# A change to a kernel

A Trainium2 kernel in raw Bass. Each change is traced through the code before it is run; then its result is given, and at the end why.

## The inputs

From the reference program:

~~~python
D_MODEL = 1024
BATCH = 1
SEQ = 128
DEPTH = 4
DEC_BATCH = 1
DEC_SEQ = 256
PAST_LEN = 128
GRID_W = 64
N_MIXERS = 3
N_ATTN_LAYERS = (DEPTH + 2) // 3
N_POOL_LAYERS = (DEPTH + 1) // 3
N_RET_LAYERS = DEPTH // 3
HEAD_DIM = 128
N_HEADS = D_MODEL // HEAD_DIM
N_KV_HEADS = 2
Q_BLOCK = 128
ROPE_THETA = 10000.0
POOL_WINDOWS = (2, 4, 8, 16)
POOL_GROUP = D_MODEL // 4
RET_HEADS = 8
RET_DK = D_MODEL // RET_HEADS
RET_DV = 2 * RET_DK
RET_CHUNK = 128
N_GROUPS = 4
EXPERTS_PER_GROUP = 4
N_EXPERTS = N_GROUPS * EXPERTS_PER_GROUP
D_EXPERT = 256
TOP_K_IN_GROUP = 2
EPS = 1e-6
kernel_name = 'hybrid_diffusion_trunk_step'
~~~

The reference program's inputs, by name, type and shape:

~~~text
x_prompt: float32 [1, 128, 1024]
x_sample: float32 [1, 256, 1024]
cache_k: float32 [1, 2, 128, 2, 128]
cache_v: float32 [1, 2, 128, 2, 128]
state_ret: float32 [1, 1, 2, 8, 128, 256]
c: float32 [1, 1024]
c_ctx: float32 [1024]
norm1: float32 [4, 1024]
norm2: float32 [4, 1024]
w_ada: float32 [4, 1024, 6144]
b_ada: float32 [4, 6144]
attn_w_qkv: float32 [2, 1024, 1536]
attn_q_norm: float32 [2, 128]
attn_k_norm: float32 [2, 128]
attn_w_o: float32 [2, 1024, 1024]
pool_w: float32 [1, 4, 256, 256]
pool_scale: float32 [1, 1024]
ret_w_in: float32 [1, 1024, 6144]
ret_decay_logit: float32 [1, 2, 8]
ret_norm: float32 [1, 2048]
ret_w_out: float32 [1, 2048, 1024]
moe_w_router_g: float32 [4, 1024, 4]
moe_b_router_g: float32 [4, 4]
moe_w_router_e: float32 [4, 1024, 16]
moe_b_router_e: float32 [4, 16]
moe_w_gate: float32 [4, 16, 1024, 256]
moe_w_up: float32 [4, 16, 1024, 256]
moe_w_down: float32 [4, 16, 256, 1024]
norm_f: float32 [1024]
~~~

## The kernel

This version passes the check below. Parts that the changes do not touch are left out, as marked.

~~~python
from contextlib import ExitStack
import numpy as np
D = 1024
KD = D // 128
SEQ, DEC, PAST = 128, 256, 128
TILES = (SEQ + DEC) // 128
T = TILES * 128
COND = (0, 1, 1)
DEPTH = 4
HEADS, KV, HD = 8, 2, 128
NQKV = (HEADS + 2 * KV) * HD
NQK = HEADS + KV
RH, RK, RV = 8, 128, 256
GROUPS, PER = 4, 4
EXPERTS = GROUPS * PER
FE = 256
CAP = 64
SLOTS = 2 * CAP
# ... lines 19 to 24 left out
EPS = 1e-6
# ... lines 26 to 31 left out
def shape_constants():
    p = np.arange(128, dtype=np.float32)
    ident = np.eye(128, dtype=np.float32)
# ... lines 35 to 50 left out
    scale = np.float32(RK ** -0.5)
# ... lines 52 to 59 left out
    rope = np.stack([np.stack([cos, cos], 2), np.stack([-sin, sin], 2)], 1).reshape(2, 128, 2 * 128)
    rope = np.ascontiguousarray(rope.transpose(1, 0, 2))
# ... lines 62 to 67 left out
def build_trunk(nc, A, O, depth=DEPTH):
    import concourse.bass as bass
    from concourse import mybir
    F, R, I32 = mybir.dt.float32, mybir.dt.float32r, mybir.dt.int32
    ALU, ACT, AX = mybir.AluOpType, mybir.ActivationFunctionType, mybir.AxisListType
    ds = bass.ds
    PE, V, S, G = nc.tensor, nc.vector, nc.scalar, nc.gpsimd
    size = lambda shape: 4 * int(np.prod(shape))
# ... lines 76 to 81 left out
    def keep(name, shape, dt=F):
        return place(name, shape, dt)[0]
# ... lines 84 to 90 left out
    gate_bc = keep("gate_bc", [2, D])
    tmp_at = top[0]
    tmp = keep("residual_term", [2, 512])
    mraw = keep("ada_raw", [DEPTH, 48, 2])
    mods = keep("mods", [48, 2])
    kb = keep("const_base", [3 * 128 + 2 + 4 + QUADS - 1 + 64 + STEPS + EXPERTS * EXPERTS + UNITS + 2 * EXPERTS])
    vecs = keep("vector_rows", [3, 128])
    vT = keep("vectors", [96 + 192])
    cond32 = keep("cond_columns", [KD, 32])
    wr = keep("router_weights", [DEPTH, KD, 32])
# ... lines 101 to 107 stand in the diff
    unit_ids = keep("unit_experts", [DEPTH, UNITS], I32)
# ... lines 109 to 115 stand in the diff
    def region(*items, start=base):
        out, at = [], start
        for name, shape, *dt in items:
            t, at = place(name, shape, *(dt or [F]), at=at)
# ... lines 120 to 129 stand in the diff
    (oT, qT), _ = region(("oT", [HEADS, T]), ("qT", [HEADS, T]))
    (hp, win_a, win_b, icnt), _ = region(("h_padded", [KD, PW]), ("win_a", [2, PW]), ("win_b", [2, PW]),
                                         ("inv_count", [4, PW]), start=mix0)
    (uT,), dn_end = region(("pool_u", [KD, PW]), start=dn2_at)
    assert dn_end <= dn2_at + 2 * size([2, D])
    (yTo, rMT), dn_end = region(("yT_odd", [RH, T]), ("ret_mask", [RH, 128]), start=dn2_at)
# ... lines 136 to 147 stand in the diff
    assert dn_end <= dn_at + 2 * size([2, D])
    (yTe,), _ = region(("yT_even", [RH, T]))
    (hlo,), _ = region(("h_lo", [TILES, D], R))
# ... lines 151 to 158 stand in the diff
                                   start=mod_at)
    assert hg_end <= mod_at + size([4, D])
    (ofin,), _ = region(("y_final", [TILES, D]), start=mix0)
    y_rows = nc.dram_tensor("y_by_slot", (EXPERTS * CAP + UNITS * SUB, D), F, kind="Internal").ap()
    ident, tri, iota = kb[:, 0:128], kb[:, 128:256], kb[:, 256:384]
# ... lines 164 to 167 left out
    hpow, quad, at = kb[:, at:at + 32], kb[:, at + 32:at + 64], at + 64
# ... lines 169 to 173 left out
    ps = [nc.alloc_psum_tensor(f"bank{i}", [128, 512], F) for i in range(8)]
    sems = {}
    def sem(name):
        if name not in sems:
            sems[name] = nc.alloc_semaphore(name)
        return sems[name]
# ... lines 180 to 228 left out
    def atleast(eng, name, n):
        eng.wait_ge(sem(name), n + CREDIT.get(name, 0))
# ... lines 231 to 282 left out
        for half in range(2):
# ... lines 284 to 291 left out
    def _(sp):
# ... lines 293 to 326 left out
        for l in range(depth):
# ... lines 328 to 338 left out
            if l % 3 == 2:
# ... lines 340 to 353 left out
                sp.wait_ge(sem("ret_y"), RH)
# ... lines 355 to 415 left out
            sp.dma_start(dst, ofin[:, t, :]).then_inc(sem("stored"), 16)
        sp.wait_ge(sem("stored"), 16 * TILES)
# ... lines 418 to 429 stand in the diff
            last = PE.matmul(ps[bank][:, q * 128:(q + 1) * 128],
# ... lines 431 to 445 stand in the diff
        for kk in range(2):
# ... lines 447 to 482 left out
    def pe_attention(pe, l):
        f, a = first_panel["mix", l], l // 3
        def turn(heads, banks):
            for h in heads:
                b = ps[banks[h % len(banks)]]
                done = NQK * a + h
                if h - heads[0] >= len(banks):
                    pe.wait_ge(sem("qkT_sb"), done + 1 - len(banks))
                for t in range(TILES):
                    last = PE.transpose(b[:, t * 128:(t + 1) * 128], qkv[:, t, h * HD:(h + 1) * HD], ident)
                if h >= HEADS:
                    last = PE.transpose(b[:, 384:512], ckv[:, 0, (h - HEADS) * HD:(h - HEADS + 1) * HD], ident)
                last.then_inc(sem("qkT_ps"), 1)
# ... lines 496 to 499 left out
        pe.wait_ge(sem("hT_dve"), KD // 2 * (2 * l + 1))
        pe.wait_ge(sem("hT_act"), KD // 2 * (2 * l + 1))
        for i in range(3):
            panel_landed(pe, f + i)
            if i == 1 and l:
                pe.wait_ge(sem("gate_bc"), 4 * (2 * l + 1))
            if i == 2:
                pe.wait_ge(sem("qkv_sb"), 9 * a + 3)
            for t in range(TILES):
                pe_project(pe, f + i, t, KD, lambda k, t: hT[:, k, t * 128:(t + 1) * 128], (0, 4, 0)[i] + t)
                if l or i or t:
                    ada_turn(FIRST_ADA + 3 * i + t)
# ... lines 512 to 521 stand in the diff
        turn(range(0, HEADS), (4, 5, 6))
        if l == 0:
# ... lines 524 to 532 stand in the diff
        pe.wait_ge(sem("qk_ready"), 3 * TILES * (a + 1))
        turn(range(HEADS, NQK), (0, 1))
        pe.wait_ge(sem("qkT_sb"), NQK * (a + 1))
        def scores(h):
# ... lines 537 to 539 left out
            PE.matmul(ps[b0][:, 0:128], qT[:, h, 0:128], kT[:, g, 0:128], start=True, stop=True)
            PE.matmul(ps[b0][:, 128:512], qT[:, h, 128:256], kT[:, g, 128:512], start=True, stop=True)
# ... lines 542 to 589 left out
            pe_static_columns(pe, STATIC_ADA - 1)
# ... lines 591 to 598 stand in the diff
            for t in range(TILES):
# ... lines 600 to 606 left out
    def pe_retention(pe, l):
        f = first_panel["mix", l]
# ... lines 609 to 616 stand in the diff
                pe.wait_ge(sem(f"ada_landed{2 + j}"), 48 * (STATIC_ADA // 2) + 48 * h)
# ... lines 618 to 646 left out
        def mix(h):
# ... lines 648 to 674 left out
            PE.matmul(ps[5][:, 0:256], rqb[:, 1, :], rs0[:, 1, :], start=False, stop=True).then_inc(sem("ret_O_ps"), 1)
# ... lines 676 to 697 left out
        for half in range(2):
# ... lines 699 to 709 left out
    def pe_route(pe, l):
        n = 2 * l + 1
        pe.wait_ge(sem("hT_dve"), KD // 2 * (n + 1))
        pe.wait_ge(sem("hT_act"), KD // 2 * (n + 1))
        pe.wait_ge(sem("router_pad"), 1)
        pe.wait_ge(sem("router_landed"), 64 * DEPTH)
        for kk in range(2):
            for g in range(4):
# ... lines 718 to 728 stand in the diff
            PE.matmul(ps[2][:, t * 16:(t + 1) * 16], tri, asg[:, t, :], start=True, stop=t == 0)
            for u in range(t):
                PE.matmul(ps[2][:, t * 16:(t + 1) * 16], ones[:], asg[:, u, :], start=False, stop=u == t - 1)
# ... lines 732 to 738 stand in the diff
                last = PE.matmul(ps[half][:], Pm[:, j, t, :], part[:, t, half * 512:half * 512 + 512],
                                 start=t == 0 and n == 0, stop=t == TILES - 1 and n == 1)
        last.then_inc(sem(signal), 1)
    def pe_gathered_T(pe, signal):
        for k in range(KD):
            last = PE.transpose(ps[k // 4][:, (k % 4) * 128:(k % 4) * 128 + 128],
                                hgt[:].rearrange("p (c k) -> p k c", k=KD)[:, k, :], ident)
# ... lines 746 to 801 left out
        for half in range(2):
# ... lines 803 to 821 left out
        for half in range(2):
# ... lines 823 to 833 left out
    def _(pe):
        pe.wait_ge(sem("vec_landed"), 32)
        pe.wait_ge(sem("const_landed"), 16)
        for a in range(3):
            last = PE.transpose(ps[0][:, a * 96:(a + 1) * 96], vecs[0:96, a, :], ident[0:96, 0:96])
# ... lines 839 to 844 left out
        for l in range(depth):
# ... lines 846 to 859 stand in the diff
                pe_row(pe, l, q)
# ... lines 861 to 864 left out
        pe.wait_ge(sem("rstd"), TILES * (2 * depth + 1))
        for half in range(2):
# ... lines 867 to 878 left out
    def _(dve):
        step = Order(dve, "dve_step")
# ... lines 881 to 898 left out
        def ada_mod(l, idx, p, bank=4):
            atleast(dve, "ada_col", idx + 1)
# ... lines 901 to 916 stand in the diff
                    last = V.tensor_scalar(hT_out(l, sub, k, c), src, mod_col(1 + 3 * sub, k, c),
                                           mod_col(3 * sub, k, c), ALU.mult, ALU.add)
                last.then_inc(sem("hT_dve"), 1)
        def residual(l, order):
            b = prj_base[l] + (3 * TILES if l % 3 == 0 else 0)
            dve.wait_ge(sem("gate_bc"), 4 * (2 * l + 1))
            for m in range(2 * TILES):
# ... lines 924 to 929 left out
                V.tensor_tensor(tmp[:, m % 2, :], ps[3 * half + t][:], gate_bc[:, COND[t], half * 512:half * 512 + 512],
                                ALU.mult).then_inc(sem("mix_term"), 1)
        def attention(l):
# ... lines 933 to 937 left out
            for i, (h0, h1) in enumerate(((0, 4), (4, 8), (8, NQK))):
# ... lines 939 to 949 left out
                for t in range(TILES):
# ... lines 951 to 966 left out
                    V.tensor_tensor(qkv[:, t, o], qkv[:, t, o], ropet[:, o], ALU.add).then_inc(sem("qk_ready"), 1)
# ... lines 968 to 971 left out
            def maxima(h):
# ... lines 973 to 978 left out
                V.tensor_scalar(mx[:, 2 + h % 2, :], mx[:, h % 2, :], -float(HD) ** -0.5, None, ALU.mult).then_inc(sem("neg_max"), 1)
# ... lines 980 to 995 left out
        def pool(l):
            dve.wait_ge(sem("pool_pads"), 1)
            dve.wait_ge(sem("hT_dve"), KD // 2 * (2 * l + 1))
            dve.wait_ge(sem("hT_act"), KD // 2 * (2 * l + 1))
            dve.wait_ge(sem("count_landed"), 16)
            for g, win in enumerate(WINDOWS):
# ... lines 1002 to 1012 left out
                V.tensor_tensor(uT[:, 2 * g:2 * g + 2, PAD:PW - PAD], dst[:, :, PAD:PW - PAD],
                                hp[:, 2 * g:2 * g + 2, PAD:PW - PAD], ALU.subtract).then_inc(sem("pool_u"), 1)
                dve.wait_ge(sem("pool_u"), g + 1)
        def decay_tables():
# ... lines 1017 to 1033 left out
            for h in range(RH):
# ... lines 1035 to 1037 left out
                V.tensor_tensor(rMT[:, h, :], rMT[:, h, :], rof[:, h % 2, 0:128], ALU.add).then_inc(sem("mask_done"), 1)
        def retention(l):
            decay_tables()
            dve.wait_ge(sem("mask_exp"), 2 * RH + 1)
            dve.wait_ge(sem("mask_done"), RH)
            with dve.Fori(0, RH) as h:
                step.enter(h, 5)
                dve.wait_ge(sem("ret_qkv"), h + 1)
                V.tensor_copy(rqkv[:, 1, :], ps[1][:]).then_inc(sem("ret_in_sb"), 1)
# ... lines 1047 to 1052 left out
                V.tensor_copy(rqT[:], ps[5][:, 0:T]).then_inc(sem("ret_T_sb"), 1)
# ... lines 1054 to 1082 left out
                V.tensor_tensor(rof[:], rof[:], rg[:], ALU.mult).then_inc(sem("ret_y"), 1)
# ... lines 1084 to 1094 left out
        def route(l):
# ... lines 1096 to 1123 left out
            for t in range(TILES):
                last = V.tensor_tensor(asg[:, t, :].rearrange("p (g e) -> p g e", g=4),
# ... lines 1126 to 1135 stand in the diff
        counted, excl = rt[:, 480:544], rt[:, 544:560]
        def units(l):
# ... lines 1138 to 1151 left out
            step(V.tensor_scalar(ids, ids, -1.0, float(EXPERTS), ALU.mult, ALU.add))
            step(V.tensor_scalar(ids, ids, float(EXPERTS - 1), None, ALU.min))
# ... lines 1154 to 1158 left out
            step(V.tensor_tensor(uprod, b(excl), numbers, ALU.is_gt))
            step(V.tensor_tensor(ue[:], ue[:], uprod, ALU.subtract))
# ... lines 1161 to 1166 stand in the diff
            step(V.tensor_reduce(rank_u[:, t, :], uprod, AX.X, ALU.add))
            step(V.tensor_tensor(rank_u[:, t, :], rank_u[:, t, :], first, ALU.subtract))
# ... lines 1169 to 1178 left out
        def token_slots(l):
# ... lines 1180 to 1195 left out
            step(last)
            for i, oh in enumerate((oh1, oh2)):
# ... lines 1198 to 1213 stand in the diff
                last = V.tensor_tensor(Pm[:, j, t, :].rearrange("p (s c) -> p s c", s=units_n),
                                       iota[:, 0:width].unsqueeze(1).broadcast_to([128, units_n, width]),
# ... lines 1216 to 1237 left out
        def row(l, q):
# ... lines 1239 to 1244 left out
            V.tensor_tensor(act[:], ps[2][:, FE:2 * FE], silu[:], ALU.mult).then_inc(sem("row_act"), 1)
# ... lines 1246 to 1248 left out
        def more(n, p):
# ... lines 1250 to 1252 left out
            V.tensor_tensor(act[:], ps[2][:, FE:2 * FE], silu[:], ALU.mult).then_inc(sem("o_act"), 1)
        def combine(l):
            for t in range(TILES):
# ... lines 1256 to 1258 left out
                term = V.tensor_tensor(ytok[:, 1, t, :], ytok[:, 1, t, :], gate_bc[:, COND[t], :], ALU.mult)
# ... lines 1260 to 1264 left out
        dve.wait_ge(sem("vT_ps"), 1)
        V.memset(cond32[:], 0.0)
# ... lines 1267 to 1273 stand in the diff
                collect(0, 0, FIRST_ADA)
                finish_mods(0, (0, 1))
# ... lines 1276 to 1281 left out
            elif l % 3 == 1:
                pool(l)
            else:
                retention(l)
            residual(l, step)
# ... lines 1287 to 1296 stand in the diff
            units(l)
            shares(l)
            for q in range(ROWS):
# ... lines 1300 to 1302 left out
                elif q <= TILES:
                    unit_ranks(q - 1)
            more_quads(dve, more, passes, l)
            dve.wait_ge(sem("gate_bc"), 4 * (2 * l + 2))
# ... lines 1307 to 1313 stand in the diff
            for half in range(2):
                o = slice(half * 512, half * 512 + 512)
                last = V.scalar_tensor_tensor(ofin[:, t, o], x[:, t, o], rstd[:, t:t + 1], ps[4 + half][:], ALU.mult, ALU.mult)
            last.then_inc(sem("final_ready"), 1)
    @block.scalar
    def _(act_e):
        e = act_e
        step = Order(e, "act_step")
        def sum_squares(n):
# ... lines 1323 to 1348 stand in the diff
                for c, src in enumerate((ps[k % 4][:, 0:128], ps[k % 4][:, 128:T])):
# ... lines 1350 to 1366 stand in the diff
            S.activation(mpan[:], ps[bank][:, 0:ADA_N], ACT.Copy).then_inc(sem("ada_evac"), 1)
        def attention(l):
            a = l // 3
            e.dma_start(ckv[:, 0, :], A["cache_k"][0, a].rearrange("s h d -> s (h d)")).then_inc(sem("cache_landed"), 16)
            e.dma_start(ckv[:, 1, :], A["cache_v"][0, a].rearrange("s h d -> s (h d)")).then_inc(sem("cache_landed"), 16)
            e.dma_start(gqk[:, 0, :], A["attn_q_norm"][a:a + 1, :].broadcast_to([128, HD])).then_inc(sem("attn_landed"), 16)
            e.dma_start(gqk[:, 1, :], A["attn_k_norm"][a:a + 1, :].broadcast_to([128, HD])).then_inc(sem("attn_landed"), 16)
            e.dma_start(rope[:], A["k_rope"]).then_inc(sem("attn_landed"), 32)
            def panel_rows(i):
                for t in range(TILES):
                    e.wait_ge(sem("proj_done"), prj_base[l] + 3 * i + t + 1)
                    S.activation(qkv[:, t, i * 512:(i + 1) * 512], ps[(0, 4, 0)[i] + t][:], ACT.Copy).then_inc(sem("qkv_sb"), 1)
                    if l == 0:
# ... lines 1380 to 1388 stand in the diff
                    e.dma_start(y_rows[SLOTS * (ROWS + p):SLOTS * (ROWS + p + 1), :], tmp[:].rearrange("p a n -> p (a n)"))\
                        .then_inc(sem("zeros_stored"), 16)
# ... lines 1391 to 1398 stand in the diff
                if h < HEADS:
                    S.activation(qT[:, h, :], b[:, 0:T], ACT.Copy).then_inc(sem("qkT_sb"), 1)
                else:
                    S.activation(kT[:, h - HEADS, 0:128], b[:, 0:128], ACT.Copy)
                    S.activation(kT[:, h - HEADS, 128:256], b[:, 384:512], ACT.Copy)
                    S.activation(kT[:, h - HEADS, 256:512], b[:, 128:384], ACT.Copy).then_inc(sem("qkT_sb"), 1)
            e.dma_start(O["new_cache_k"][0, a].rearrange("s h d -> s (h d)"), qkv[:, 0, HEADS * HD:NQK * HD])\
                .then_inc(sem("cache_stored"), 16)
            e.dma_start(O["new_cache_v"][0, a].rearrange("s h d -> s (h d)"), qkv[:, 0, NQK * HD:])\
                .then_inc(sem("cache_stored"), 16)
            def soft(h):
# ... lines 1410 to 1414 left out
                for u, (src, lo, hi) in enumerate(units):
                    S.activation(prob[:, h % 2, lo:hi], src, ACT.Exp, bias=stat[:, 6 + 3 * (h % 2) + u:7 + 3 * (h % 2) + u],
                                 scale=float(HD) ** -0.5, accum_out=stat[:, 12 + 3 * (h % 2) + u:13 + 3 * (h % 2) + u])\
                        .then_inc(sem("prob"), 1)
            def probs_T(h):
# ... lines 1420 to 1423 left out
                S.activation(probT[:, h % 2, 0:512], ps[4][:], ACT.Copy).then_inc(sem("probT_sb"), 1)
                e.wait_ge(sem("probT_ps"), 2 * n + 2)
                S.activation(probT[:, h % 2, 512:896], ps[5][:, 0:384], ACT.Copy).then_inc(sem("probT_sb"), 1)
# ... lines 1427 to 1429 left out
            for h in range(HEADS):
# ... lines 1431 to 1439 left out
                S.activation(oT[:, h, :], ps[6][:, 0:T], ACT.Copy).then_inc(sem("oT_sb"), 1)
                if l == 0:
                    ada_copy(20 + 3 * h, 7)
            if l == 0:
                for idx in range(42, STATIC_ADA):
# ... lines 1445 to 1451 stand in the diff
            e.wait_ge(sem("decay_in"), 1)
            S.activation(rsm[:, 32:48], rsm[:, 16:32], ACT.Exp).then_inc(sem("decay_exp"), 1)
            e.wait_ge(sem("log_decay"), 1)
            lgc = lambda d, h: rsm[:, 96 + 8 * d + h:97 + 8 * d + h]
            for h in range(RH):
                if h >= 2:
                    e.wait_ge(sem("mask_done"), h - 1)
                S.activation(rMT[:, h, :], kret[:, 0:128], ACT.Exp, scale=lgc(0, h)).then_inc(sem("mask_exp"), 1)
                S.activation(rof[:, h % 2, 0:128], kret[:, 256:384], ACT.Exp, scale=lgc(1, h)).then_inc(sem("mask_exp"), 1)
# ... lines 1461 to 1464 left out
            S.activation(rsm[:, 128:144], rsm[:, 96:112], ACT.Exp, scale=128.0).then_inc(sem("mask_exp"), 1)
            st_in, st_out = A["state_ret"], O["new_state_ret"]
            e.wait_ge(sem("mask_done"), RH)
            with e.Fori(0, RH) as h:
                atleast(e, "ret_O_ps", h)
                e.dma_start(rs0[:], st_in[0, 0, :, ds(h, 1)].rearrange("a o k v -> k (a o) v")).then_inc(sem("state_in"), 16)
                e.wait_ge(sem("ret_qkv"), h + 1)
                for t in (0, 2):
                    S.activation(rqkv[:, t, :], ps[t][:], ACT.Copy).then_inc(sem("ret_in_sb"), 1)
                e.wait_ge(sem("ret_gate"), h + 1)
                S.activation(rg[:, 0:2, :], ps[3][:].rearrange("p (t v) -> p t v", t=2), ACT.Silu)
                S.activation(rg[:, 2, :], ps[4][:, 0:256], ACT.Silu).then_inc(sem("ret_gate_sb"), 1)
                e.wait_ge(sem("ret_T_ps"), h + 1)
                S.activation(rkT[:], ps[6][:, 0:T], ACT.Copy).then_inc(sem("ret_T_sb"), 1)
                e.wait_ge(sem("ret_U_ps"), h + 1)
                atleast(e, "state_stored", 16 * h)
                S.activation(rso[:], ps[5][:].rearrange("p (a v) -> p a v", a=2), ACT.Copy).then_inc(sem("ret_state_out"), 1)
                e.wait_ge(sem("ret_state_out"), h + 1)
                e.dma_start(st_out[0, 0, :, ds(h, 1)].rearrange("a o k v -> k (a o) v"), rso[:]).then_inc(sem("state_stored"), 16)
# ... lines 1484 to 1486 left out
                for c in range(2):
                    e.wait_ge(sem("ret_yT_ps"), 2 * h + c + 1)
                    S.activation((yTe, yTo)[c][:, ds(h, 1), :].rearrange("p o t -> p (o t)"), ps[6 - c][:, 0:T], ACT.Copy)\
                        .then_inc(sem("ret_yT_sb"), 1)
        def route(l):
# ... lines 1492 to 1501 stand in the diff
            n = ROWS * l + q
# ... lines 1503 to 1505 left out
            S.activation(hgt[:, 0:512], ps[0][:], ACT.Copy).then_inc(sem("row_hgt_act"), 1)
        def row_turned(l, q):
# ... lines 1508 to 1511 left out
            S.activation(hg[:, q % 2, 0:4, :], ps[0][:].rearrange("p (k s) -> p k s", k=4), ACT.Copy).then_inc(sem("row_hg_act"), 1)
        def row(l, q):
# ... lines 1514 to 1517 left out
            S.activation(silu[:], ps[2][:, 0:FE], ACT.Silu).then_inc(sem("row_silu"), 1)
# ... lines 1519 to 1523 left out
            S.activation(actT[:], ps[3][:, 0:256].rearrange("p (c s) -> p c s", c=2), ACT.Copy).then_inc(sem("row_actT_sb"), 1)
            if rows_of(l, q):
                e.wait_ge(sem(f"y_stored{par}"), 16 * rows_of(l, q))
            for half in range(2):
                e.wait_ge(sem("row_down"), 2 * n + half + 1)
                S.activation(ybuf[:, par, half * 512:half * 512 + 512], ps[6 + half][:], ACT.Copy).then_inc(sem("row_y"), 1)
# ... lines 1530 to 1532 left out
            e.dma_start(y_rows[SLOTS * q:SLOTS * q + SLOTS, :], ybuf[:, par, :]).then_inc(sem(f"y_stored{par}"), 16)
        def more(n, p):
            atleast(e, "o_gather", 2 * n + 2)
            S.activation(hgt[:, 0:512], ps[0][:], ACT.Copy)
            S.activation(hgt[:, 512:1024], ps[1][:], ACT.Copy).then_inc(sem("o_hgt"), 1)
            atleast(e, "o_hT", n + 1)
            S.activation(hg[:, 1, 0:4, :], ps[0][:].rearrange("p (k s) -> p k s", k=4), ACT.Copy)
            S.activation(hg[:, 1, 4:8, :], ps[1][:].rearrange("p (k s) -> p k s", k=4), ACT.Copy).then_inc(sem("o_hg"), 1)
            atleast(e, "o_gateup", n + 1)
            S.activation(silu[:], ps[2][:, 0:FE], ACT.Silu).then_inc(sem("o_silu"), 1)
            atleast(e, "o_actT", n + 1)
            S.activation(actT[:], ps[3][:, 0:256].rearrange("p (c s) -> p c s", c=2), ACT.Copy).then_inc(sem("o_actT_sb"), 1)
            atleast(e, "o_down", n + 1)
            S.activation(ybuf[:, 1, 0:512], ps[6][:], ACT.Copy)
            S.activation(ybuf[:, 1, 512:1024], ps[7][:], ACT.Copy).then_inc(sem("o_y"), 1)
            atleast(e, "o_y", n + 1)
            e.dma_start(y_rows[ds(SLOTS * ROWS + SLOTS * p, SLOTS), :], ybuf[:, 1, :]).then_inc(sem("o_stored"), 16)
            atleast(e, "o_stored", 16 * n + 16)
        def scale_rows(l):
            for t in range(TILES):
                e.wait_ge(sem(f"y_gathered{t}"), 32 * (l + 1))
                S.activation(ytok[:, 0, t, :], ytok[:, 0, t, :], ACT.Copy, scale=rt[:, 403 + t:404 + t]).then_inc(sem("y_scaled"), 1)
# ... lines 1555 to 1561 left out
        S.activation(cond32[:, :, 1], vT[:, 88:96], ACT.Silu).then_inc(sem("cond_ready"), 1)
# ... lines 1563 to 1568 left out
        for l in range(depth):
            norm(l, 0)
            if l:
                gate(2 * l)
            if l % 3 == 0:
# ... lines 1574 to 1582 stand in the diff
            row_gathered(l, 0)
# ... lines 1584 to 1593 left out
    def _(pool):
        for name, c in CREDIT.items():
# ... lines 1596 to 1603 stand in the diff
            pool.wait_ge(sem("y_stored0"), 16 * 5 * (l + 1))
            pool.wait_ge(sem("y_stored1"), 16 * 4 * (l + 1))
            for t in range(TILES):
                for a in range(2):
                    G.indirect_dma_start(ytok[:, a, t, :], None, y_rows[:],
                                         bass.IndirectOffsetOnAxis(slot_of_token[:, a, t:t + 1], 0)).then_inc(sem(f"y_gathered{t}"), 16)
            for t in range(TILES - 1):
                pool.wait_ge(sem("moe_term"), (TILES - 1) * l + t + 1)
                G.tensor_tensor(x[:, t, :], x[:, t, :], ytok[:, 1, t, :], ALU.add).then_inc(sem(f"moe_added{t}"), 1)
        G.memset(wr[:, :, :, 20:32], 0.0).then_inc(sem("router_pad"), 1)
        G.memset(tmp[:], 0.0).then_inc(sem("zeros"), 1)
        pool.wait_ge(sem("const_landed"), 16)
        for l in range(depth):
            a = l // 3
            inverse_root(2 * l)
            if l % 3 == 0:
                for i, (h0, h1) in enumerate(((0, 4), (4, 8), (8, NQK))):
                    pool.wait_ge(sem("qk_ms"), 3 * a + i + 1)
                    G.tensor_tensor(stat[:, 64 + 3 * h0:64 + 3 * h1], stat[:, 32 + 3 * h0:32 + 3 * h1],
                                    hpow[:, 0:3 * (h1 - h0)], ALU.pow).then_inc(sem("qk_rstd"), 1)
# ... lines 1624 to 1627 left out
            else:
                with pool.Fori(0, RH) as h:
                    pool.wait_ge(sem("ret_var"), h + 1)
                    G.tensor_tensor(rsm[:, 176:179], rsm[:, 172:175], hpow[:, 0:3], ALU.pow).then_inc(sem("ret_rstd"), 1)
            for m in range(2 * TILES):
                half, t = m // TILES, m % TILES
                o = slice(half * 512, half * 512 + 512)
# ... lines 1635 to 1643 stand in the diff
_INS = ["x_prompt", "x_sample", "cache_k", "cache_v", "state_ret", "w_ada", "b_ada", "attn_w_qkv", "attn_q_norm",
        "attn_k_norm", "attn_w_o", "pool_w", "ret_w_in", "ret_decay_logit", "ret_norm", "ret_w_out",
        "moe_w_router_g", "moe_b_router_g", "moe_w_router_e", "moe_b_router_e", "moe_w_gate", "moe_w_up", "moe_w_down"]
_OUTS = {"y_prompt": (1, SEQ, D), "y_sample": (1, DEC, D), "new_cache_k": (1, 2, SEQ, KV, HD),
         "new_cache_v": (1, 2, SEQ, KV, HD), "new_state_ret": (1, 1, 2, RH, RK, RV)}
# ... lines 1649 to 1666 left out
~~~

## The check

Each version is built for the chip and then run in the instruction-level simulator with its race detector on. The run must end, and the outputs must be finite and agree with the reference within bounds. A version can fail by a data race, a semaphore race, a deadlock, NaN or inf, wrong values, a read of memory that it has not written, or a refusal by the build. The simulator fills memory that was never written with NaN and refuses most reads of bytes that still belong to an earlier tile.

## Change 1, to the kernel above

~~~diff
--- before.py
+++ after.py
@@ -101,7 +101,7 @@
     rb = keep("router_bias", [DEPTH, 20])
     mpan = keep("ada_panel_rows", [ADA_N])
     ssq = keep("sum_squares", [4])
-    msq = keep("mean_squares", [4])
+    diag = keep("rstd_diagonal", [TILES, 128])
     rstd = keep("rstd", [4])
     rankm = keep("rank_in_expert", [TILES, EXPERTS])
     extra = keep("more_quads", [2 * DEPTH], I32)
@@ -109,7 +109,7 @@
     slot_of_token = keep("slot_of_token", [2, TILES], I32)
     ones = keep("ones", [128])
     mod_at = top[0]
-    mod_bc = keep("mod_bc", [4, D])
+    keep("gather_place", [4, D])
     lpart = keep("logit_parts", [T])
     rt = keep("route_scratch", [640])
     base = top[0]
@@ -120,10 +120,11 @@
             out.append(t)
         assert at <= nc.sbuf_usable_end, (at, nc.sbuf_usable_end)
         return out, at
-    (xn, hT), mix0 = region(("xn", [TILES, D]), ("hT", [KD, T]))
-    (qkv, kT, ckv, rope, gqk, stat), att0 = region(
+    (sqx, _, _, hT), mix0 = region(("squares", [D]), ("unused", [D]), ("unused2", [D]), ("hT", [KD, T]))
+    (qkv, kT, ckv, rope), att0 = region(
         ("qkv", [TILES, NQKV]), ("kT", [KV, 512]), ("cache_rows", [2, KV * HD]), ("rope_tab", [2, 256]),
-        ("qk_gain", [2, HD]), ("attn_stat", [96]), start=mix0)
+        start=mix0)
+    (gqk, stat), _ = region(("qk_gain", [2, HD]), ("attn_stat", [96]), start=mod_at)
     (prob, probT), dn_end = region(("prob", [2, 896]), ("probT", [2, 896]), start=dn2_at)
     assert dn_end <= dn2_at + 2 * size([2, D])
     (sqv, ropet), _ = region(("qk_sq", [NQK * HD]), ("rope_t", [NQK * HD]), start=dn2_at)
@@ -136,12 +137,12 @@
     assert dn_end <= dn2_at + 2 * size([2, D])
     (rqT, rkT), tmp_end = region(("ret_qT", [T]), ("ret_kT", [T]), start=tmp_at)
     assert tmp_end <= tmp_at + size([2, 512])
-    (rqkv, rg, rkd, rqf, rqb, rST, rs0, rs1, rso, rof, kret,
-     rsm), _ = region(
+    (rqkv, rg, rkd, rqf, rqb, rST, rs0, rs1, rso, rof, kret), _ = region(
         ("ret_qkv_sb", [TILES, 512]), ("ret_gate", [TILES, RV]), ("ret_k_decayed", [4, RK]),
         ("ret_q_fwd", [2, 128]), ("ret_q_bwd", [2, 128]), ("ret_scoresT", [TILES, 128]),
         ("ret_state_in", [2, RV]), ("ret_state_mid", [2, RV]), ("ret_state_out", [2, RV]),
-        ("ret_o", [TILES, RV]), ("k_ret_sb", [6 * 128 + 2]), ("ret_small", [192]), start=mix0)
+        ("ret_o", [TILES, RV]), ("k_ret_sb", [6 * 128 + 2]), start=mix0)
+    (rsm,), _ = region(("ret_small", [192]), start=mod_at)
     rq, rk, rv = rqkv[:, :, 0:RK], rqkv[:, :, RK:2 * RK], rqkv[:, :, 2 * RK:512]
     (rnorm, rdf, rdb), dn_end = region(("ret_gain", [RH, RV]), ("ret_dec_f", [RH, 128]), ("ret_dec_b", [RH, 128]),
                                        start=dn_at)
@@ -151,8 +152,8 @@
     (ybuf, ue, rank_u), y_end = region(("y_rows", [2, D]), ("unit_expert_hot", [UNITS, EXPERTS]), ("unit_rank", [TILES, UNITS]),
                                        start=base + size([TILES, D]))
     assert y_end <= mix0
-    (htok, hhi, silu, act, actT), _ = region(
-        ("h_tok", [TILES, D]), ("h_hi", [TILES, D], R), ("silu", [FE]), ("act", [FE]), ("actT", [2, SLOTS]), start=mix0)
+    (silu, act, actT, hhi), _ = region(("silu", [FE]), ("act", [FE]), ("actT", [2, SLOTS]), ("h_hi", [TILES, D], R),
+                                       start=mix0 + size([TILES, D]) - size([4, FE]))
     (ytok,), _ = region(("y_of_token", [2, TILES, D]), start=mix0)
     uprod = lpart[:, 0:UNITS * EXPERTS].rearrange("p (u e) -> p u e", e=EXPERTS)
     (hgt, hg, Pm), hg_end = region(("h_gathered", [D]), ("hT_gathered", [2, KD, SLOTS]), ("P", [2, TILES, SLOTS], R),
@@ -418,12 +419,18 @@
         sp.wait_ge(sem("cache_stored"), 32 * ((depth + 2) // 3))
         atleast(sp, "state_stored", 16 * RH)
     def pe_norm(pe, n):
-        pe.wait_ge(sem("xn_ready"), TILES * (n + 1))
-        for k in range(KD):
-            if k >= 4:
-                pe.wait_ge(sem(("hT_dve", "hT_act")[k % 2]), KD // 2 * n + (k - 4) // 2 + 1)
-            for t in range(TILES):
-                last = PE.transpose(ps[k % 4][:, t * 128:(t + 1) * 128], xn[:, t, k * 128:(k + 1) * 128], ident)
+        def turn(t, k):
+            return PE.matmul(ps[k % 4][:, t * 128:(t + 1) * 128], x[:, t, k * 128:(k + 1) * 128], diag[:, t, :], start=True, stop=True)
+        for t in range(TILES):
+            pe.wait_ge(sem("diag"), TILES * n + t + 1)
+            for k in range(4):
+                last = turn(t, k)
+                if t == TILES - 1:
+                    last.then_inc(sem("hT_ps"), 1)
+        for k in range(4, KD):
+            pe.wait_ge(sem(("hT_dve", "hT_act")[k % 2]), KD // 2 * n + (k - 4) // 2 + 1)
+            for t in range(TILES):
+                last = turn(t, k)
             last.then_inc(sem("hT_ps"), 1)
     def pe_broadcast(bank, v, c, half):
         for q in range(4):
@@ -431,15 +438,10 @@
                              mods[:, v * KD + 4 * half + q, c:c + 1].broadcast_to([128, 128]), ident,
                              start=True, stop=True)
         return last
-    def pe_gate_bc(pe, n, v, bank0=4):
+    def pe_gate_bc(pe, n, v, banks):
         for c in range(2):
             for half in range(2):
-                pe_broadcast(bank0 + 2 * c + half, v, c, half).then_inc(sem("gate_ps"), 1)
-    def pe_mod_bc(pe, l, bank0=4):
-        for i in range(8):
-            if i >= 4:
-                pe.wait_ge(sem("mod_bc"), 8 * l + i - 3)
-            pe_broadcast(bank0 + i % 4, (4, 3)[i // 4], (i // 2) % 2, i % 2).then_inc(sem("mod_ps"), 1)
+                pe_broadcast(banks[2 * c + half], v, c, half).then_inc(sem("gate_ps"), 1)
     def pe_ada_product(pe, idx, src, bank=4):
         atleast(pe, "ada_evac", idx)
         atleast(pe, "ada_mod", idx)
@@ -512,10 +514,7 @@
                 else:
                     pe_static_product(pe, FIRST_ADA)
         pe.wait_ge(sem("qkv_sb"), 9 * a + 6)
-        if l:
-            pe_mod_bc(pe, l)
-            pe.wait_ge(sem("mod_bc"), 8 * (l + 1))
-        else:
+        if l == 0:
             ada_turn(15)
         pe.wait_ge(sem("cache_landed"), 32 * (a + 1))
         pe.wait_ge(sem("qk_ready"), 3 * TILES * a + 2 * TILES)
@@ -524,9 +523,7 @@
             pe_static_columns(pe, 15)
             pe.wait_ge(sem("mods_ready"), 2)
             pe.wait_ge(sem("qkv_sb"), 9 * a + 9)
-            pe_mod_bc(pe, l, 0)
-            pe.wait_ge(sem("mod_bc"), 8)
-            pe_gate_bc(pe, 0, 2, 0)
+            pe_gate_bc(pe, 0, 2, (0, 1, 2, 3))
             pe.wait_ge(sem("gate_bc"), 4)
             pe_static_product(pe, 16)
             ada_turn(17)
@@ -591,8 +588,6 @@
     def pe_pool(pe, l):
         f = first_panel["mix", l]
         pe.wait_ge(sem("gate_bc"), 4 * (2 * l + 1))
-        pe_mod_bc(pe, l)
-        pe.wait_ge(sem("mod_bc"), 8 * (l + 1))
         panel_landed(pe, f)
         for half in range(2):
             pe.wait_ge(sem("pool_u"), 2 * half + 2)
@@ -609,8 +604,6 @@
         pe.wait_ge(sem("hT_dve"), KD // 2 * (2 * l + 1))
         pe.wait_ge(sem("hT_act"), KD // 2 * (2 * l + 1))
         pe.wait_ge(sem("gate_bc"), 4 * (2 * l + 1))
-        pe_mod_bc(pe, l)
-        pe.wait_ge(sem("mod_bc"), 8 * (l + 1))
         def ada_steps(h):
             idx = (l + 1) * ADA_P + 2 * h
             def product(j):
@@ -718,11 +711,20 @@
                 last = PE.matmul(ps[2][32 * g:32 * g + 32, 0:T], wr[:, l, 2 * g + kk, :], hT[:, 2 * g + kk, :],
                                  start=kk == 0, stop=kk == 1)
         last.then_inc(sem("logit_parts_ps"), 1)
+        def tokens(m):
+            half, t = divmod(m, TILES)
+            for k in range(4):
+                last = PE.transpose(ps[(4, 5, 6, 7, 0, 1)[m]][:, k * 128:(k + 1) * 128],
+                                    hT[:, 4 * half + k, t * 128:(t + 1) * 128], ident)
+            last.then_inc(sem("h_tokens"), 1)
+        for m in range(TILES):
+            tokens(m)
         pe.wait_ge(sem("logit_parts"), l + 1)
         for t in range(TILES):
             last = PE.matmul(ps[3][:, t * 20:(t + 1) * 20], lpart[:, t * 128:(t + 1) * 128], quad[:, 0:20], start=True, stop=True)
         last.then_inc(sem("logits"), 1)
-        pe_gate_bc(pe, n, 5)
+        for m in range(TILES, 2 * TILES):
+            tokens(m)
         pe.wait_ge(sem("assigned"), l + 1)
         asg = rt[:, 96:96 + TILES * EXPERTS].rearrange("p (t e) -> p t e", t=TILES)
         for t in range(TILES):
@@ -732,7 +734,6 @@
         for t in range(TILES):
             last = PE.matmul(ps[2][:, 48:64], ones[:], asg[:, t, :], start=t == 0, stop=t == TILES - 1)
         last.then_inc(sem("ranks"), 1)
-        pe.wait_ge(sem("gate_bc"), 4 * (n + 1))
     def pe_gather(pe, j, half, signal):
         for t in range(TILES):
             for n, part in enumerate((hhi, hlo)):
@@ -846,14 +847,18 @@
             pe.wait_ge(sem("mods_ready"), l + 2 if l else 1)
             pe_norm(pe, 2 * l)
             if l:
-                pe_gate_bc(pe, 2 * l, 2)
+                pe_gate_bc(pe, 2 * l, 2, (4, 5, 6, 7))
             (pe_attention, pe_pool, pe_retention)[l % 3](pe, l)
             if l == 0:
                 atleast(pe, "ada_mod", STATIC_ADA)
+            pe.wait_ge(sem("mix_term"), 6 * l + 3)
+            pe_gate_bc(pe, 2 * l + 1, 5, (0, 1, 2, 6))
+            pe.wait_ge(sem("gate_bc"), 4 * (2 * l + 2))
             pe_norm(pe, 2 * l + 1)
             pe_route(pe, l)
-            pe.wait_ge(sem("h_lo"), TILES * (l + 1))
+            pe.wait_ge(sem("h_lo"), 2 * TILES * l + TILES)
             pe_row_gather(pe, l, 0, 0)
+            pe.wait_ge(sem("h_lo"), 2 * TILES * (l + 1))
             pe_row_gather(pe, l, 0, 1)
             pe_row_T(pe, l, 0)
             for q in range(ROWS):
@@ -901,16 +906,14 @@
             V.tensor_tensor(mraw[:, l, ds(3 * p, 3), :], ps[bank][:, ADA_N:ADA_N + 6].rearrange("q (c o) -> q c o", c=3),
                             biasT[:, ds(l * 48 + 3 * p, 3)].unsqueeze(2).broadcast_to([128, 3, 2]), ALU.add)\
                 .then_inc(sem("ada_mod"), 1)
-        def mean_square(n):
-            for t in range(TILES):
-                dve.wait_ge(sem("ssq"), TILES * n + t + 1)
-                V.tensor_scalar(msq[:, t:t + 1], ssq[:, t:t + 1], 1.0 / D, EPS, ALU.mult, ALU.add).then_inc(sem("msq"), 1)
+        def diagonals(n):
+            for t in range(TILES):
+                dve.wait_ge(sem("rstd"), TILES * n + t + 1)
+                V.tensor_scalar(diag[:, t, :], ident, rstd[:, t:t + 1], float(D) ** 0.5, ALU.mult, ALU.mult).then_inc(sem("diag"), 1)
         def norm(l, sub):
             n = 2 * l + sub
             if n:
-                mean_square(n)
-            if sub == 1:
-                token_major(l, 0)
+                diagonals(n)
             for k in range(0, KD, 2):
                 dve.wait_ge(sem("hT_ps"), KD * n + k + 1)
                 for c, src in enumerate((ps[k % 4][:, 0:128], ps[k % 4][:, 128:T])):
@@ -1126,10 +1129,10 @@
                                        ohg[:, t, :].unsqueeze(2).broadcast_to([128, 4, 4]),
                                        les2[:, t, :].unsqueeze(1).broadcast_to([128, 4, 4]), ALU.mult)
             last.then_inc(sem("assigned"), 1)
-            dve.wait_ge(sem("h_hi"), TILES * (l + 1))
-            V.tensor_tensor(hlo[:, 2, :], htok[:, 2, :], hhi[:, 2, :].bitcast(F), ALU.subtract).then_inc(sem("h_lo"), 1)
             step(V.tensor_tensor(ein[:, :, 0:4], lg[:, :, 0:4], b4(gmax), ALU.subtract))
             V.tensor_tensor(ein[:, :, 4], m2, m1, ALU.subtract).then_inc(sem("route_exp_in"), 1)
+            for m in range(TILES):
+                low_part(l, m)
             dve.wait_ge(sem("ranks"), l + 1)
             step(V.scalar_tensor_tensor(rk16, ps[2][:, 0:48].rearrange("p (t e) -> p t e", t=TILES), 1.0, asg, ALU.add, ALU.mult))
             step(V.tensor_scalar(rankm[:], rk16, -1.0, None, ALU.add))
@@ -1161,6 +1164,11 @@
             step(V.tensor_tensor(uprod, ue[:], b(excl), ALU.mult))
             step(V.tensor_reduce(first, uprod, AX.X, ALU.add))
             step(V.scalar_tensor_tensor(first, first, -float(SUB), unit_first, ALU.mult, ALU.add))
+        def low_part(l, m):
+            half, t = divmod(m, TILES)
+            o = slice(half * 512, half * 512 + 512)
+            dve.wait_ge(sem("h_hi"), 2 * TILES * l + m + 1)
+            V.tensor_tensor(hlo[:, t, o], ps[(4, 5, 6, 7, 0, 1)[m]][:], hhi[:, t, o].bitcast(F), ALU.subtract).then_inc(sem("h_lo"), 1)
         def unit_ranks(t):
             first = rt[:, 600:600 + UNITS]
             step(V.tensor_tensor(uprod, ue[:], rankm[:, t, :].unsqueeze(1).broadcast_to([128, UNITS, EXPERTS]), ALU.mult))
@@ -1198,16 +1206,6 @@
                 step(V.tensor_tensor(les2, oh, les, ALU.mult))
                 step(V.tensor_reduce(picked[:, i, :], les2, AX.X, ALU.add))
             V.tensor_copy(slot_of_token[:], picked).then_inc(sem("slots_known"), 1)
-        def token_major(l, t):
-            if t == 0:
-                if l % 3 == 0:
-                    dve.wait_ge(sem("cache_stored"), 32 * (l // 3 + 1))
-                elif l % 3 == 2:
-                    atleast(dve, "state_stored", 16 * RH)
-                dve.wait_ge(sem("mod_bc"), 8 * (l + 1))
-            dve.wait_ge(sem("xn_ready"), TILES * (2 * l + 1) + t + 1)
-            step(V.tensor_tensor(htok[:, t, :], xn[:, t, :], mod_bc[:, COND[t], :], ALU.mult))
-            V.tensor_tensor(htok[:, t, :], htok[:, t, :], mod_bc[:, 2 + COND[t], :], ALU.add).then_inc(sem("h_tok"), 1)
         def place(j, table, u, units_n, signal):
             width = SLOTS // units_n
             for t in range(TILES):
@@ -1267,7 +1265,8 @@
         V.memset(ones[:], 1.0)
         V.tensor_copy(vT[:], ps[0][:, 0:288]).then_inc(sem("vT_sb"), 1)
         dve.wait_ge(sem("vT_sb"), 1)
-        mean_square(0)
+        V.tensor_scalar(vT[:, 72:80], vT[:, 72:80], float(D) ** 0.5, None, ALU.mult)
+        diagonals(0)
         passes = []
         for l in range(depth):
             if l == 0:
@@ -1287,10 +1286,10 @@
             if l == 0:
                 collect(2, 0, ADA_P)
             norm(l, 1)
-            token_major(l, 1)
-            token_major(l, 2)
             route(l)
             row_place(l, 0)
+            for m in range(TILES, 2 * TILES):
+                low_part(l, m)
             step(V.tensor_copy(counted, ps[2][:, 0:64]))
             row_gathered(l, 0)
             row_turned(l, 0)
@@ -1307,7 +1306,6 @@
             dve.wait_ge(sem("mix_added"), 6 * (l + 1))
             combine(l)
         n = 2 * depth
-        mean_square(n)
         dve.wait_ge(sem("rstd"), TILES * (n + 1))
         dve.wait_ge(sem("normf_ps"), 1)
         for t in range(TILES):
@@ -1323,26 +1321,22 @@
             if n == 0:
                 e.wait_ge(sem("x_landed"), 32)
             if n:
-                e.wait_ge(sem("msq"), TILES * n)
+                e.wait_ge(sem("rstd"), TILES * n)
             for t in range(TILES):
                 if n % 2:
                     e.wait_ge(sem("mix_added"), 6 * (n // 2) + TILES + t + 1)
                 elif n:
                     e.wait_ge(sem(f"moe_added{t}"), n // 2)
-                squares = xn[:, t, :] if n % 2 == 0 else \
+                squares = sqx[:] if n % 2 == 0 else \
                     (kT.rearrange("p g s -> p (g s)"), hp[:, 0:4].rearrange("p k s -> p (k s)"),
                      rqkv[:, 0:2].rearrange("p t n -> p (t n)"))[n // 2 % 3][:, 0:D]
-                if n % 2 and t:
+                if t:
                     e.wait_ge(sem("ssq"), TILES * n + t)
                 S.activation(squares, x[:, t, :], ACT.Square, accum_out=ssq[:, t:t + 1]).then_inc(sem("ssq"), 1)
         def norm(l, sub):
             n = 2 * l + sub
             if n:
                 sum_squares(n)
-            e.wait_ge(sem("ssq"), TILES * (n + 1))
-            for t in range(TILES):
-                e.wait_ge(sem("rstd"), TILES * n + t + 1)
-                S.activation(xn[:, t, :], x[:, t, :], ACT.Copy, scale=rstd[:, t:t + 1]).then_inc(sem("xn_ready"), 1)
             e.wait_ge(sem("mods_ready"), l + 2 if n else 1)
             for k in range(1, KD, 2):
                 e.wait_ge(sem("hT_ps"), KD * n + k + 1)
@@ -1350,17 +1344,12 @@
                     last = S.activation(hT_out(l, sub, k, c), src, ACT.Identity, bias=mod_col(3 * sub, k, c),
                                         scale=mod_col(1 + 3 * sub, k, c))
                 last.then_inc(sem("hT_act"), 1)
-        def gate(n, bank0=4):
+        def gate(n, banks=(4, 5, 6, 7)):
             for c in range(2):
                 for half in range(2):
                     e.wait_ge(sem("gate_ps"), 4 * n + 2 * c + half + 1)
-                    S.activation(gate_bc[:, c, half * 512:half * 512 + 512], ps[bank0 + 2 * c + half][:], ACT.Copy)\
+                    S.activation(gate_bc[:, c, half * 512:half * 512 + 512], ps[banks[2 * c + half]][:], ACT.Copy)\
                         .then_inc(sem("gate_bc"), 1)
-        def mod_copies(l, bank0=4):
-            for i in range(8):
-                e.wait_ge(sem("mod_ps"), 8 * l + i + 1)
-                S.activation(mod_bc[:, i // 2, (i % 2) * 512:(i % 2) * 512 + 512], ps[bank0 + i % 4][:], ACT.Copy)\
-                    .then_inc(sem("mod_bc"), 1)
         def ada_copy(idx, bank=4):
             e.wait_ge(sem("ada_product"), idx + 1)
             atleast(e, "ada_col", idx)
@@ -1380,9 +1369,7 @@
                         ada_copy(FIRST_ADA + 3 * i + t, 7)
             for i in range(3):
                 panel_rows(i)
-            if l:
-                mod_copies(l)
-            else:
+            if l == 0:
                 ada_copy(15, 7)
                 e.wait_ge(sem("zeros"), 1)
                 for p in range(QUADS - 1):
@@ -1391,8 +1378,7 @@
             for h in range(NQK):
                 b = ps[4 + h % 3] if h < HEADS else ps[h % 2]
                 if h == HEADS and l == 0:
-                    mod_copies(l, 0)
-                    gate(0, 0)
+                    gate(0, (0, 1, 2, 3))
                     ada_copy(16, 7)
                     ada_copy(17, 7)
                 e.wait_ge(sem("qkT_ps"), NQK * a + h + 1)
@@ -1445,7 +1431,6 @@
                     ada_copy(idx, 7)
         def retention(l):
             kr = A["k_ret"]
-            mod_copies(l)
             e.dma_start(kret[:], kr).then_inc(sem("ret_const"), 16)
             e.dma_start(rsm[:, 0:16], A["ret_decay_logit"].rearrange("l a h -> l (a h)").broadcast_to([128, 16])).then_inc(sem("ret_const"), 16)
             e.dma_start(rnorm[:].rearrange("p h v -> p (h v)"), A["ret_norm"].broadcast_to([128, RH * RV])).then_inc(sem("ret_const"), 16)
@@ -1492,10 +1477,10 @@
             n = 2 * l + 1
             e.wait_ge(sem("logit_parts_ps"), l + 1)
             S.activation(lpart[:], ps[2][:, 0:T], ACT.Copy).then_inc(sem("logit_parts"), 1)
-            for t in range(TILES):
-                e.wait_ge(sem("h_tok"), TILES * l + t + 1)
-                S.activation(hhi[:, t, :], htok[:, t, :], ACT.Copy).then_inc(sem("h_hi"), 1)
-            gate(n)
+            for m in range(2 * TILES):
+                half, t = divmod(m, TILES)
+                e.wait_ge(sem("h_tokens"), 2 * TILES * l + m + 1)
+                S.activation(hhi[:, t, half * 512:half * 512 + 512], ps[(4, 5, 6, 7, 0, 1)[m]][:], ACT.Copy).then_inc(sem("h_hi"), 1)
             e.wait_ge(sem("route_exp_in"), l + 1)
             S.activation(rt[:, 385:400], rt[:, 370:385], ACT.Exp).then_inc(sem("route_exp"), 1)
         def row_gathered(l, q):
@@ -1574,9 +1559,10 @@
                 attention(l)
             elif l % 3 == 1:
                 e.dma_start(icnt[:], A["k_cnt"].rearrange("(o g) w -> o g w", o=1).broadcast_to([128, 4, PW])).then_inc(sem("count_landed"), 16)
-                mod_copies(l)
             else:
                 retention(l)
+            e.wait_ge(sem("mix_term"), 6 * (l + 1))
+            gate(2 * l + 1, (0, 1, 2, 6))
             norm(l, 1)
             route(l)
             S.preload_act_table(ACT.Silu)
@@ -1596,8 +1582,8 @@
             pool.sem_inc(sem(name), c)
         def inverse_root(n):
             for t in range(TILES):
-                pool.wait_ge(sem("msq"), TILES * n + t + 1)
-                G.tensor_tensor(rstd[:, t:t + 1], msq[:, t:t + 1], hpow[:, 0:1], ALU.pow).then_inc(sem("rstd"), 1)
+                pool.wait_ge(sem("ssq"), TILES * n + t + 1)
+                G.tensor_scalar(rstd[:, t:t + 1], ssq[:, t:t + 1], D * EPS, -0.5, ALU.add, ALU.pow).then_inc(sem("rstd"), 1)
         def combine(l):
             pool.wait_ge(sem("slots_known"), l + 1)
             pool.wait_ge(sem("rows_done"), l + 1)
@@ -1635,9 +1621,6 @@
                 pool.wait_ge(sem("mix_term"), 6 * l + m + 1)
                 G.tensor_tensor(x[:, t, o], x[:, t, o], tmp[:, m % 2, :], ALU.add).then_inc(sem("mix_added"), 1)
             inverse_root(2 * l + 1)
-            for t in range(2):
-                pool.wait_ge(sem("h_hi"), TILES * l + t + 1)
-                G.tensor_tensor(hlo[:, t, :], htok[:, t, :], hhi[:, t, :].bitcast(F), ALU.subtract).then_inc(sem("h_lo"), 1)
             combine(l)
         inverse_root(2 * depth)
     ctx.close()
~~~

### Trace

1. Hunks in order.
 - `msq` is replaced by `diag` [3,128]; `mod_bc` becomes an unnamed `gather_place` of the same size.
 - `xn` goes; `sqx` takes the first of three D-sized pieces, so `hT` keeps its address. `gqk`, `stat` and `rsm` move to `mod_at`; `htok` goes; `silu`, `act`, `actT` move before `hhi`.
 - `pe_norm` multiplies `x` by `diag` into banks 0-3. `pe_mod_bc` is removed with its calls; `pe_gate_bc` takes a bank list.
 - `pe_route` transposes `hT` into banks (4,5,6,7,0,1), semaphore `h_tokens`. The gate broadcast moves ahead of norm 2l+1, to banks 0,1,2,6. `h_lo` thresholds become 6l+3 and 6l+6.
 - DVE: `diagonals`, `low_part`; `token_major` and `mean_square` removed; the final gain is scaled by sqrt(D).
 - ACT: squares into `sqx`, `h_hi` from PSUM, gate moved, `mod_copies` removed.
 - Pool: `inverse_root` from `ssq`; its `h_lo` work removed.

2. Does the norm algebra hold? Pool gives (ssq + D·EPS)^-0.5, and the true 1/rms is sqrt(D) times that. `diag` holds ident × rstd × sqrt(D). The matmul with `x` stationary and `diag` moving gives x.T scaled per token, with 128 fp32 columns per piece. The final output uses unscaled `rstd`, and `vT[:, 72:80]` is multiplied by sqrt(D) in compensation, if those columns hold the final gain, as the use suggests. All operands are SBUF reads with PSUM written by PE. Pool's `tensor_scalar` touches only SBUF. The arithmetic closes.

3. Counts for norm. `ssq` reaches 3n+t+1, Pool raises `rstd` to 3n+t+1, DVE raises `diag` to the same, and PE waits on it. For n=0: 1, 2, 3. `hT_ps` gets four increments at t=2 (k=0..3) and four for k=4..7, so 8n+8, equal to KD(n+1). ACT's next `sum_squares(n)` waits `rstd` at 3n before reusing `ssq`; that covers Pool's reading. Rewriting `diag` follows new sums, which need the residual that depends on the earlier transposes. No cycle here.

4. Is the moved gate broadcast safe? `residual` reads banks `3*half + t` in order 0..5. PE waits `mix_term` 6l+3, so banks 0,1,2 are released. ACT waits 6l+6 before overwriting `gate_bc`, so all six residual reads are done. PE then waits `gate_bc` 4(2l+2) before norm, which also frees banks 3, 4 and 5 through ACT's 6l+6 wait. Bank 6's last users inside the mixers lie partly in omitted lines; attention's shown read is the `oT` copy, whose result the output projection needs.

5. Routing transposes: m=0,1,2 use 4,5,6; m=3 uses 7; m=4 uses 0; m=5 uses 1. PE entered after full `hT_dve` and `hT_act`, so banks 0 and 1 were evacuated. ACT copies bank m into `hhi` and raises `h_hi` to 6l+m+1; DVE then reads the same bank in `low_part`, waiting `h_hi` 6l+m+1. ACT and DVE therefore meet a given bank in turn. The logits and ranks use banks 3 and 2, apart from these.

6. Who frees bank 0 before the gather reuses it? PE runs
 `pe.wait_ge(sem("h_lo"), 2 * TILES * l + TILES)` then `pe_row_gather(pe, l, 0, 0)`.
 For l=0 the threshold is 3, met by m=0,1,2 (banks 4,5,6). `pe_gather` writes `ps[half][:]`, and for half 0 that is all of bank 0. ACT's `row_gathered` confirms it by copying `ps[0]` to `hgt[:, 0:512]`.
 On DVE the order is `route(l)` (m=0..2), `row_place(l, 0)`, then `low_part` for m=3 (bank 7), m=4 (bank 0), m=5 (bank 1). So `low_part(0, 4)` reads bank 0 after the placement.

7. Could another wait order that read? The body of `pe_row_gather` is omitted. It needs `Pm`, and DVE writes that in `row_place`, ahead of `low_part(4)`; a wait for it does not cover the later read. DVE's reading is not ordered. The printed wait that covers it, `h_lo` at 6l+6, stands after half 0 and before half 1. So with `h_lo`=3 and `Pm` placed, PE starts writing bank 0 while DVE is at m=3 or m=4. The Trainium skill's PSUM page says a TensorE write and a VectorE read on the same bank and quadrant at once raise `PSUM_COLLISION`, with no arbitration. Bank 1 is covered: m=5 precedes the 6l+6 wait.

8. Waits lost with `token_major`: `cache_stored` 32(l//3+1) and `state_stored` 16·RH on DVE. Do the bytes still get overwritten? The cache stores read `qkv[:, 0, 1024:1536]`, bytes mix0+4096..6144. `ytok` starts at mix0, so the indirect load of `ytok[:, 0, 1, :]` covers mix0+4096..8192. Ahead of these loads Pool's `combine` waits only `slots_known`, `rows_done` and `y_stored`. None names the cache stores; the final SP wait is later.

9. Retention, l=2: `rso` follows 6144+3072+2048+1024+1024+1536+2048+2048 = 18944 bytes, so it spans mix0+18944..20992. `hhi` starts at mix0+12288+... with silu+act+actT = 4096 ahead: start mix0+12288-4096, then hhi at mix0+12288, through 24576. It covers `rso`. ACT formerly waited `h_tok`, behind `state_stored`; now `route` waits `h_tokens` instead. The last state store, issued from ACT, completes asynchronously: the DMA page gives the completion semaphore as the ordering available. In the loop only `state_stored` 16·h is waited, which leaves the eighth store open in the printed lines.

10. Other moved places. `sqx` overlays `hlo`'s first tile, but layer l+1's squares wait `moe_added`, far behind the gathers. `rsm` and `stat` at `mod_at` share bytes with `hgt`, written only after the mixer of that layer. `hg_end` is still asserted against the same 4·D. Space grows by 1504 bytes in the kept part, while several region items leave the mixer areas. `h_lo` is now incremented by DVE alone, six per layer, so no mixed producers.

11. Weighing. The earliest fault is in layer 0: PE's half-0 gather into bank 0 against DVE's `low_part(0, 4)`, with a threshold of 3 that omits m=4. The lost store waits in steps 8 and 9 are races of the same kind, met later. No deadlock or build refusal showed. The forecast is a data race in PSUM bank 0.

Verdict before the run: it fails with a data race (chance of passing: 6 in 100).

### Result

The version was refused by the build.

~~~text
AssertionError: tensor_scalar on nc.gpsimd: op0=add and op1=pow must each be one of bypass, add, subtract, mult, max, min, is_equal, is_gt, is_ge, is_le, is_lt, the Pool engine's TENSOR_SCALAR op set (neuron-cc: NCC_IXCG966 "Instruction engine check failed (Pool)"; a bit-vector op pair is a Vector-engine-only form there, NCC_IBIR766). not_equal and the bit-vector ops run on nc.vector.tensor_scalar; divide, pow, mod and abs_max on neither engine's tensor_scalar
  line 1647, in kernel: build_trunk(nc, A, O)
  line 1579, in build_trunk: @block.gpsimd
  line 1604, in _: inverse_root(2 * l)
  line 1586, in inverse_root: G.tensor_scalar(rstd[:, t:t + 1], ssq[:, t:t + 1], D * EPS, -0.5, ALU.add, ALU.pow).then_inc(sem("rstd"), 1)
~~~

## Trying a fix

The message refuses `tensor_scalar` on `nc.gpsimd` with op0=add and op1=pow, in `inverse_root(2 * l)`: `pow` is outside the Pool engine's set for that instruction. The change set this off by replacing the `tensor_tensor` power over `msq` with one fused instruction over `ssq`. A repair must keep (ssq + D·EPS)^-0.5 on Pool: the permitted `add` into `rstd`, a wait for it, then `tensor_tensor` with `hpow`, which the old line and `qk_rstd` already use. This keeps `msq` and its DVE work removed. No other printed Pool line has the slip. The refusal also hid two races: step 6's bank 0 read, cured by `h_lo` at 6l+5, and step 9's last state store, whose completion ACT must await before writing `hhi`.

~~~diff
--- before.py
+++ after.py
@@ -857,5 +857,5 @@
             pe_norm(pe, 2 * l + 1)
             pe_route(pe, l)
-            pe.wait_ge(sem("h_lo"), 2 * TILES * l + TILES)
+            pe.wait_ge(sem("h_lo"), 2 * TILES * l + 2 * TILES - 1)
             pe_row_gather(pe, l, 0, 0)
             pe.wait_ge(sem("h_lo"), 2 * TILES * (l + 1))
@@ -1478,4 +1478,6 @@
             e.wait_ge(sem("logit_parts_ps"), l + 1)
             S.activation(lpart[:], ps[2][:, 0:T], ACT.Copy).then_inc(sem("logit_parts"), 1)
+            if l % 3 == 2:
+                atleast(e, "state_stored", 16 * RH)
             for m in range(2 * TILES):
                 half, t = divmod(m, TILES)
@@ -1584,5 +1586,7 @@
             for t in range(TILES):
                 pool.wait_ge(sem("ssq"), TILES * n + t + 1)
-                G.tensor_scalar(rstd[:, t:t + 1], ssq[:, t:t + 1], D * EPS, -0.5, ALU.add, ALU.pow).then_inc(sem("rstd"), 1)
+                G.tensor_scalar(rstd[:, t:t + 1], ssq[:, t:t + 1], D * EPS, None, ALU.add).then_inc(sem("ssq_eps"), 1)
+                pool.wait_ge(sem("ssq_eps"), TILES * n + t + 1)
+                G.tensor_tensor(rstd[:, t:t + 1], rstd[:, t:t + 1], hpow[:, 0:1], ALU.pow).then_inc(sem("rstd"), 1)
         def combine(l):
             pool.wait_ge(sem("slots_known"), l + 1)
~~~

Both Pool forms are permitted, and `ssq_eps` follows the count of `rstd`, so the refusal should go. At 6l+5, `low_part(l, 4)` has read bank 0; none of the six low parts needs the gather, so no cycle appears. Step 8's overwrite is probably ordered already: the later `y_rows` stores on ACT's queue write after the cache stores' reads on each ring. The left-out lines and the moved buffers remain the main risk. Chance of passing: 72 in 100.

The patched version passed the check.

The pass confirms that the split Pool form builds and runs; the patched version was not run on a chip. The patch cures the refusal. It also adds two waits: the half-0 gather waits for `low_part` through m=4, and ACT waits for the state stores. Neither added wait was tested alone, and both races rest partly on left-out lines. Adding `D * EPS` on DVE, with `pow` left on Pool in the `tensor_tensor` form, should also serve, so the repair did not have to stay wholly on Pool; that version was not run.

## Why change 1 failed

The deciding rule is in the build's message: the legality of an ALU op belongs to the engine and the instruction form together. Before the change, DVE's `mean_square` did the scaling and the addition, and Pool raised `msq` to a power through `G.tensor_tensor` with `hpow[:, 0:1]`. That form kept `pow` legal. The build stopped at the first call, at l=0, before any ordering could be simulated.

On a chip. The build refuses this version, so no program exists and nothing reaches a chip.

The trace in hindsight. Step 2 went wrong in taking it as given that Pool yields (ssq + D·EPS)^-0.5: "Pool's `tensor_scalar` touches only SBUF" is true, but it checks memory and not whether the op pair is legal. The diff showed `pow` moving from `G.tensor_tensor` with an exponent operand to `tensor_scalar` with an immediate; that change of form called for the op check. Step 11 then said no build refusal showed, and took the bank 0 race for the earliest fault.

Step 9 miscounts: `silu`, `act` and `actT` take 1024 bytes each, 3072 in all, so `hhi` spans mix0+11264 to mix0+23552. It still covers `rso`.

The races of steps 6, 7 and 9 are likely, but no run showed them: the failing version was never simulated, and the patched version orders both places.

Step 8 stopped too early, and step 11 then counted its lost wait as a race, which it likely is not. ACT issues the cache stores and later the `y_rows` stores, all over 128 partitions, so they likely share the same rings. Within one ring a later packet's write comes after an earlier packet's read. Pool's waits on `y_stored0` and `y_stored1` then cover the reads of `qkv`, and the patched version passed without a `cache_stored` wait there.

To carry over. When a change moves an ALU op to another engine or another instruction form, check it against the set allowed for that engine and form together, as `pow` passed in `tensor_tensor` here and was refused in `tensor_scalar`. Do this before weighing races, because a build refusal comes first.
